# A change to a kernel

A Trainium2 kernel in Tile. Each change is traced through the code before it is run; then its result is given, and at the end why.

## The inputs

From the reference program:

~~~python
D_MODEL = 1024
BATCH = 1
SEQ = 256
DEPTH = 2
HEAD_DIM = 64
D_MIX = D_MODEL
D_FF = 2752
EPS = 1e-6
NEG_INF = -1e30
BLOCK = 128
CONV_CH = D_MODEL // 2
CONV_WIDTH = 31
SWA_Q_HEADS = (D_MIX - CONV_CH) // HEAD_DIM
SWA_KV_HEADS = 2
SWA_GROUP = SWA_Q_HEADS // SWA_KV_HEADS
SWA_WINDOW = 128
EVEN_IN = 2 * CONV_CH + (SWA_Q_HEADS + 2 * SWA_KV_HEADS) * HEAD_DIM
DIL_HEADS = 8
DIL_PAIRS = ((128, 1), (512, 4), (2048, 16))
POOL_CH = D_MIX - DIL_HEADS * HEAD_DIM
POOL_SIZES = (2, 4, 8, 16)
POOL_GROUP = POOL_CH // len(POOL_SIZES)
ODD_IN = 3 * DIL_HEADS * HEAD_DIM + POOL_CH
N_EVEN = (DEPTH + 1) // 2
N_ODD = DEPTH // 2
kernel_name = "hybrid_conv_swa_dilated_pool_macaron"
_drawn_inputs = setup_inputs
def setup_inputs(seed: int = 0) -> dict:
    key = jax.random.key(seed)
    ks = jax.random.split(key, 24)
    def nrm(k, shape, scale):
        return scale * jax.random.normal(k, shape, jnp.float32)
    return {
        "x": nrm(ks[0], (BATCH, SEQ, D_MODEL), 1.0),
        "norm_g": 1.0 + nrm(ks[1], (DEPTH, 3, D_MODEL), 0.05),
        "ffn_w_gate": nrm(ks[2], (DEPTH, 2, D_MODEL, D_FF), D_MODEL ** -0.5),
        "ffn_w_up": nrm(ks[3], (DEPTH, 2, D_MODEL, D_FF), D_MODEL ** -0.5),
        "ffn_w_down": nrm(ks[4], (DEPTH, 2, D_FF, D_MODEL), D_FF ** -0.5),
        "ev_w_in": nrm(ks[5], (N_EVEN, D_MODEL, EVEN_IN), D_MODEL ** -0.5),
        "ev_w_out": nrm(ks[6], (N_EVEN, D_MIX, D_MODEL), D_MIX ** -0.5),
        "ev_conv_w": nrm(ks[7], (N_EVEN, CONV_WIDTH, CONV_CH), CONV_WIDTH ** -0.5),
        "ev_conv_b": nrm(ks[8], (N_EVEN, CONV_CH), 0.02),
        "ev_ln_g": 1.0 + nrm(ks[9], (N_EVEN, CONV_CH), 0.05),
        "ev_ln_b": nrm(ks[10], (N_EVEN, CONV_CH), 0.02),
        "ev_q_norm_g": 1.0 + nrm(ks[11], (N_EVEN, HEAD_DIM), 0.05),
        "ev_k_norm_g": 1.0 + nrm(ks[12], (N_EVEN, HEAD_DIM), 0.05),
        "ev_sinks": nrm(ks[13], (N_EVEN, SWA_Q_HEADS), 0.5),
        "od_w_in": nrm(ks[14], (N_ODD, D_MODEL, ODD_IN), D_MODEL ** -0.5),
        "od_w_out": nrm(ks[15], (N_ODD, D_MIX, D_MODEL), D_MIX ** -0.5),
        "od_q_norm_g": 1.0 + nrm(ks[16], (N_ODD, HEAD_DIM), 0.05),
        "od_k_norm_g": 1.0 + nrm(ks[17], (N_ODD, HEAD_DIM), 0.05),
        "od_pool_w": nrm(ks[18], (N_ODD, len(POOL_SIZES), POOL_GROUP, POOL_GROUP), POOL_GROUP ** -0.5),
        "od_pool_scale": 1.0 + nrm(ks[19], (N_ODD, POOL_CH), 0.05),
    }
def setup_inputs(seed=0):
    import zlib
    import numpy as np
    out = dict(_drawn_inputs(seed))
    spreads = {}
    factors = {'ev_conv_b': 3.124,
     'ev_ln_b': 6.3,
     'ev_q_norm_g': 8.0,
     'ev_k_norm_g': 8.0,
     'ev_sinks': 28.922,
     'od_q_norm_g': 8.0,
     'od_k_norm_g': 8.0,
     'od_pool_scale': 3.209}
    for name, (base, spread) in spreads.items():
        noise = np.random.default_rng([zlib.crc32(name.encode()), seed]).standard_normal(out[name].shape)
        drawn = base * np.exp(spread * noise) if base else spread * noise
        out[name] = __import__('jax').numpy.asarray(drawn.astype(out[name].dtype))
    for name, factor in factors.items():
        out[name] = (out[name] * factor).astype(out[name].dtype)
    return out
~~~

## The kernel

This version passes the check below.

~~~python
from contextlib import ExitStack
from functools import partial
from itertools import islice
import concourse.bass as bass
import concourse.tile as tile
from concourse import mybir
from concourse._compat import with_exitstack
F32 = mybir.dt.float32
F32R = mybir.dt.float32r
I32 = mybir.dt.int32
AF = mybir.ActivationFunctionType
ALU = mybir.AluOpType
AX = mybir.AxisListType
PSUM = bass.MemoryType.PSUM
EPS = 1e-6
NEG = -1e30
LOW = -3.0e38
D = 1024
S = 256
FF = 2752
TAPS = 31
PAD = TAPS - 1
POOLS = (2, 4, 8, 16)
WB = 4
LAG = 2
CUT = 2
PRIO = 400
PADB = 16
@with_exitstack
def tile_trunk(ctx: ExitStack, tc: tile.TileContext, x, norm_g, w_gate, w_up, w_down,
               ev_in, ev_out, conv_w, conv_b, ln_g, ln_b, ev_qg, ev_kg, sinks,
               od_in, od_out, od_qg, od_kg, pool_w, pool_scale,
               c_ident, c_even, c_odd, c_band, out):
    nc = tc.nc
    const = ctx.enter_context(tc.tile_pool(name="const", bufs=1))
    raws = ctx.enter_context(tc.tile_pool(name="raws", bufs=3))
    splits = ctx.enter_context(tc.tile_pool(name="splits", bufs=WB))
    acts = ctx.enter_context(tc.tile_pool(name="acts", bufs=1))
    work = ctx.enter_context(tc.tile_pool(name="work", bufs=1))
    small = ctx.enter_context(tc.tile_pool(name="small", bufs=2))
    psum = ctx.enter_context(tc.tile_pool(name="psum", bufs=1, space=PSUM))
    def slot(name, half="h"):
        return acts.tile([128, 512], F32, name=name, tag="st" + half, bufs=12)
    def bank(name):
        return psum.tile([128, 512], F32, name=name, tag="mm", bufs=4)
    def sbank(name):
        return psum.tile([128, 512], F32, name=name, tag="sc", bufs=2)
    def tbank(name):
        return psum.tile([128, 512], F32, name=name, tag="tr", bufs=2)
    def nat(name):
        return work.tile([128, 512], F32, name=name, tag="nat", bufs=8)
    def sm(name, n):
        return small.tile([128, n], F32, name=name, tag=f"s{n}", bufs=8 if n < 8 else 3)
    ident = const.tile([128, 128], F32, name="ident")
    nc.gpsimd.dma_start(out=ident, in_=c_ident)
    vec_n = nat("vec_n")[:48, 0:128]
    nc.scalar.dma_start(out=vec_n, in_=norm_g.rearrange("l n (c p) -> (l n c) p", p=128))
    xs = [[const.tile([128, 512], F32, name=f"x{t}{d}") for d in range(2)] for t in range(2)]
    for d in range(2):
        for t in range(2):
            nc.sync.dma_start(out=xs[t][d], in_=x[0, t * 128:(t + 1) * 128, d * 512:(d + 1) * 512])
    vec_o = nat("vec_o")[:20, 0:128]
    vec_c = nat("vec_c")[:124, 0:128]
    sink_b = const.tile([128, 8], F32, name="sink_b")
    m_even = const.tile([128, 256], F32, name="m_even")
    m_odd = const.tile([128, 256], F32, name="m_odd")
    pw = const.tile([128, 4, 128], F32, name="pw")
    def columns(src, rows, name):
        ps = tbank("ps_" + name)
        nc.tensor.transpose(ps[:, :rows], src, ident[:rows, :rows])
        dst = const.tile([128, rows], F32, name=name)
        nc.vector.tensor_copy(dst, ps[:, :rows])
        return dst
    g_n = columns(vec_n, 48, "g_n")
    plan = []
    def add_unit(shape, parts):
        plan.append((shape, parts))
    def ffn_units(l, f):
        for fg in range(5):
            for w in (w_gate, w_up):
                for kh in range(2):
                    add_unit((4, 512), [(0, 128, slice(0, 512),
                             w[l, f, kh * 512:(kh + 1) * 512, fg * 512:(fg + 1) * 512])])
        for kh in range(2):
            add_unit((4, 384), [
                (0, 128, slice(192 * i, 192 * i + 192), w[l, f, kh * 512:(kh + 1) * 512, 2560:2752])
                for i, w in enumerate((w_gate, w_up))])
        for d in range(2):
            for fg in range(5):
                add_unit((4, 512), [(0, 128, slice(0, 512),
                         w_down[l, f, fg * 512:(fg + 1) * 512, d * 512:(d + 1) * 512])])
            add_unit((2, 512), [("tail", 0, slice(0, 512), w_down[l, f, 2560:2752, d * 512:(d + 1) * 512])])
    def in_units(w, cuts):
        for cut in cuts:
            for kh in range(2):
                parts, at = [], 0
                for c0, n in cut:
                    parts.append((0, 128, slice(at, at + n), w[0, kh * 512:(kh + 1) * 512, c0:c0 + n]))
                    at += n
                add_unit((4, at), parts)
    def out_units(w, permuted):
        for kh in (1, 0):
            for d in range(2):
                ws = w[0, kh * 512:(kh + 1) * 512, d * 512:(d + 1) * 512]
                if kh and permuted:
                    add_unit((4, 512), [(64 * s, 64 * s + 64, slice(0, 512), ws[s * 256:(s + 1) * 256])
                                        for s in range(2)])
                else:
                    add_unit((4, 512), [(0, 128, slice(0, 512), ws)])
    EV_CUTS = (((512, 256), (0, 256)), ((768, 256), (256, 256)), ((1024, 512),), ((1536, 256),))
    OD_CUTS = (((0, 512),), ((512, 512),), ((1024, 512),), ((1536, 512),))
    ffn_units(0, 0)
    ev0 = len(plan)
    in_units(ev_in, EV_CUTS)
    out_units(ev_out, True)
    ffn_units(0, 1)
    ffn_units(1, 0)
    od0 = len(plan)
    in_units(od_in, OD_CUTS)
    out_units(od_out, False)
    ffn_units(1, 1)
    on_pool = set(range(od0 + 10, od0 + 15))
    ready = []
    cursor = [0]
    def prepare(n):
        while len(ready) < min(n, len(plan)):
            run(unit())
    def unit():
        i = len(ready)
        steps = []
        (kc, cols), parts = plan[i]
        raw = raws.tile([128, 4, 512], F32, name="raw")
        hi = splits.tile([128, 4, 512], F32R, name="hi", tag="hi")
        lo = splits.tile([128, 4, 512], F32R, name="lo", tag="lo")
        tail = parts[0][0] == "tail"
        sub = nc.gpsimd if i in on_pool else nc.vector
        cut = 1 if i < 2 else CUT
        pieces = [(k, k + cut) for k in range(0, kc, cut)]
        if not tail:
            for k0, k1 in [(0, kc)] if i >= 2 else pieces:
                for p0, p1, cs, src in parts:
                    nc.sync.dma_start(out=raw[p0:p1, k0:k1, cs],
                                      in_=src.rearrange("(c p) n -> p c n", p=p1 - p0)[:, k0:k1])
            for k0, k1 in [(0, kc)] if i in on_pool else pieces:
                r, h, o = (w[:, k0:k1, :cols] for w in (raw, hi, lo))
                steps.append(partial(nc.scalar.activation, h, r, AF.Copy))
                steps.append(partial(sub.tensor_tensor, o, r, h.bitcast(F32), op=ALU.subtract))
        else:
            src = parts[0][3]
            nc.sync.dma_start(out=raw[:, 0], in_=src[0:128])
            for p in (0, 64):
                nc.sync.dma_start(out=raw[p:p + 64, 1], in_=src[128:192])
            steps.append(partial(nc.scalar.activation, hi[:, 0:2], raw[:, 0:2], AF.Copy))
            steps.append(partial(sub.tensor_tensor, lo[:, 0:2], raw[:, 0:2], hi[:, 0:2].bitcast(F32),
                                 op=ALU.subtract))
        ready.append((hi, lo))
        return steps
    def take():
        prepare(cursor[0] + WB)
        cursor[0] += 1
        return ready[cursor[0] - 1]
    def product(ps, lh, ll, hi, lo, cols, chunks, start, stop):
        for f in products(ps, lh, ll, hi, lo, cols, chunks, start, stop):
            f()
    def products(ps, lh, ll, hi, lo, cols, chunks, start, stop):
        seq = []
        for pn, k in chunks:
            seq += [(lh[:, k], hi[:, k, :cols])]
            if pn == 128:
                seq += [(ll[:, k], hi[:, k, :cols])]
        for pn, k in chunks:
            seq += [(lh[:pn, k], lo[:pn, k, :cols])]
        return [partial(nc.tensor.matmul, ps[:, :cols], a, b, start=start and i == 0, stop=stop and i == len(seq) - 1)
                for i, (a, b) in enumerate(seq)]
    FULL = [(128, k) for k in range(4)]
    def split_tile(*args, **kw):
        pair, steps = split_steps(*args, **kw)
        run(steps)
        return pair
    def split_steps(src, name, gain=None, tag="st", bufs=12):
        steps = []
        hi = acts.tile([128, 4, 128], F32R, name=name + "h", tag=tag + "h", bufs=bufs)
        lo = acts.tile([128, 4, 128], F32R, name=name + "l", tag=tag + "l", bufs=bufs)
        if gain is not None:
            xg = work.tile([128, 4, 128], F32, name="xg", tag="nat", bufs=8)
            steps.append(partial(nc.vector.tensor_tensor, xg, src, gain.unsqueeze(2).to_broadcast([128, 4, 128]),
                                 op=ALU.mult))
            src = xg
        steps.append(partial(nc.scalar.activation, hi, src, AF.Copy))
        steps.append(partial(nc.vector.tensor_tensor, lo, src, hi.bitcast(F32), op=ALU.subtract))
        return (hi, lo), steps
    def transposed(src, n=4, name="pt"):
        ps = tbank(name)
        for j in range(n):
            nc.tensor.transpose(ps[:, j * 128:(j + 1) * 128], src[:, j * 128:(j + 1) * 128], ident)
        return ps.rearrange("p (c q) -> p c q", c=4)
    def inv_sqrt(ss, scale, n, eng=nc.vector):
        v, a, r = sm("nv", n), sm("na", n), sm("nr", n)
        y = small.tile([128, n], I32, name="ny", tag=f"y{n}", bufs=2)
        eng.tensor_scalar(v, ss, scale, EPS, op0=ALU.mult, op1=ALU.add)
        eng.tensor_scalar(y, v.bitcast(I32), -0.5, float(0x5F3759DF), op0=ALU.mult, op1=ALU.add)
        eng.tensor_scalar(v, v, -0.5, None, op0=ALU.mult)
        cur = y.bitcast(F32)
        for i in range(3):
            eng.tensor_tensor(a, cur, cur, op=ALU.mult)
            eng.tensor_tensor(a, a, v, op=ALU.mult)
            if eng is nc.vector:
                eng.scalar_tensor_tensor(r, a, 1.5, cur, op0=ALU.add, op1=ALU.mult)
            else:
                eng.tensor_scalar(a, a, 1.5, None, op0=ALU.add)
                eng.tensor_tensor(r, cur, a, op=ALU.mult)
            cur = r
        return r
    def norm_split(n, t, d, xt):
        ts = slice(t * 128, t * 128 + 128)
        src, gain = transposed(xs[t][d]), g_n[:, n * 8 + 4 * d:n * 8 + 4 * d + 4]
        xg = work.tile([128, 4, 128], F32, name="xg", tag="nat", bufs=8)
        hi, lo = xt[:, 0, :, ts], xt[:, 1, :, ts]
        return [partial(nc.vector.tensor_tensor, xg, src, gain.unsqueeze(2).to_broadcast([128, 4, 128]), op=ALU.mult),
                partial(nc.scalar.activation, hi, xg, AF.Copy),
                partial(nc.vector.tensor_tensor, lo, xg, hi.bitcast(F32), op=ALU.subtract)]
    def norm_square(t, d, ss):
        nc.scalar.activation(nat("junk"), xs[t][d], AF.Square, accum_out=ss[:, 2 * t + d:2 * t + d + 1])
    def rstd_of(ss, eng):
        s2 = sm("s2", 2)
        sv = ss.rearrange("p (t d) -> p t d", d=2)
        eng.tensor_tensor(s2, sv[:, :, 0], sv[:, :, 1], op=ALU.add)
        r = inv_sqrt(s2, 1.0 / D, 2, eng)
        return [r[:, t:t + 1] for t in range(2)]
    class Norm:
        def __init__(self, n):
            self.n, self.ss, self.xt = n, sm("ss", 4), {}
        def steps(self, t, d):
            if d not in self.xt:
                self.xt[d] = acts.tile([128, 2, 4, S], F32R, name="xt", tag="xt", bufs=2)
            return norm_split(self.n, t, d, self.xt[d])
        def part(self, t, d):
            run(self.steps(t, d))
            norm_square(t, d, self.ss)
        def finish(self, eng=nc.gpsimd):
            self.r = rstd_of(self.ss, eng)
        def parities(self):
            ps = tbank("rT")
            for t in range(2):
                nc.tensor.transpose(ps[:, t * 128:t * 128 + 128], self.r[t].to_broadcast([128, 128]), ident)
            rp, junk = sm("rp", 2), nat("junk")
            for r in range(2):
                nc.vector.tensor_tensor(junk[:, 0:128], ps[:, r:S:2], ident, op=ALU.mult)
                nc.vector.tensor_reduce(rp[:, r:r + 1], junk[:, 0:128], axis=AX.X, op=ALU.add)
            return rp
    HALVES = [slice(t * 128, t * 128 + 128) for t in range(2)]
    PARITY = [slice(r, S, 2) for r in range(2)]
    def projects(xp, cols, tokens=HALVES):
        ps = [bank(f"pj{t}") for t in range(2)]
        def steps():
            for kh in range(2):
                hi, lo = take()
                for t in range(2):
                    h, l = (xp.xt[kh][:, i, :, tokens[t]] for i in range(2))
                    yield from products(ps[t], h, l, hi, lo, cols, FULL, kh == 0, kh == 1)
        return ps, steps()
    def project(xp, cols):
        ps, steps = projects(xp, cols)
        run(steps)
        return ps
    def run(steps, n=None):
        if isinstance(steps, list):
            for _ in range(len(steps) if n is None else min(n, len(steps))):
                steps.pop(0)()
        else:
            for f in islice(steps, n):
                f()
    def warm(func, src):
        t = sm("warm", 1)
        nc.scalar.activation(t, src, func)
    def ffn(xp, nxt, then=None):
        hts = [[None, None] for _ in range(6)]
        for fg in range(6):
            n = 512 if fg < 5 else 192
            if fg < 5:
                g = project(xp, 512)
                gs = [g[t] for t in range(2)]
            else:
                g = project(xp, 384)
                gs = [g[t][:, :192] for t in range(2)]
            sg = []
            for t in range(2):
                s = nat("sg")
                nc.scalar.activation(s[:, :n], gs[t], AF.Silu, scale=xp.r[t])
                sg.append(s)
            if fg == 5 and then is not None:
                warm(then, s[:, 0:1])
            us = project(xp, 512) if fg < 5 else [g[t][:, 192:384] for t in range(2)]
            for t in range(2):
                h = nat("h")
                nc.vector.scalar_tensor_tensor(h[:, :n], us[t] if fg == 5 else us[t][:, :], xp.r[t], sg[t][:, :n],
                                               op0=ALU.mult, op1=ALU.mult)
                if fg < 5:
                    hts[fg][t] = split_tile(transposed(h), "ht")
                else:
                    nc.vector.tensor_copy(h[:, 192:256], h[:, 128:192])
                    ps = transposed(h, 2)
                    hi = acts.tile([128, 4, 128], F32R, name="hth", tag="sth", bufs=12)
                    lo = acts.tile([128, 4, 128], F32R, name="htl", tag="stl", bufs=12)
                    nc.scalar.activation(hi[:, 0:1], ps[:, 0:1], AF.Copy)
                    nc.scalar.activation(hi[:64, 1], ps[:64, 1], AF.Copy)
                    nc.scalar.activation(lo[64:, 1], ps[64:, 1], AF.Copy)
                    nc.vector.tensor_tensor(lo[:, 0], ps[:, 0], hi[:, 0].bitcast(F32), op=ALU.subtract)
                    nc.vector.tensor_tensor(hi[64:, 1], ps[64:, 1], lo[64:, 1].bitcast(F32), op=ALU.subtract)
                    hts[fg][t] = (hi, lo)
        for d in range(2):
            ys = [bank(f"y{t}") for t in range(2)]
            for fg in range(6):
                hi, lo = take()
                chunks = FULL if fg < 5 else [(128, 0), (64, 1)]
                for t in range(2):
                    h, l = hts[fg][t]
                    product(ys[t], h, l, hi, lo, 512, chunks, fg == 0, fg == 5)
            for t in range(2):
                with tc.high_priority(offset=PRIO):
                    nc.vector.scalar_tensor_tensor(xs[t][d], ys[t], 0.5, xs[t][d], op0=ALU.mult, op1=ALU.add)
                after(nxt, t, d)
    def after(nxt, t, d):
        with tc.high_priority(offset=PRIO):
            after_(nxt, t, d)
    def after_(nxt, t, d):
        if nxt is None:
            nc.sync.dma_start(out=out[0, t * 128:(t + 1) * 128, d * 512:(d + 1) * 512], in_=xs[t][d])
        else:
            nxt.part(t, d)
            if t == 1 and d == 1:
                nxt.finish()
    def head_sums(ps, r, heads, ss, name):
        n = heads * 64
        q, sq = nat(name), nat("sq")
        nc.scalar.activation(sq[:, :n], ps[:, :n], AF.Square, scale=r)
        nc.scalar.activation(q[:, :n], ps[:, :n], AF.Copy, scale=r)
        nc.vector.tensor_reduce(ss, sq[:, :n].rearrange("p (h e) -> p h e", e=64), axis=AX.X, op=ALU.add)
        return q
    def head_norm(q, rh, heads, paired=False):
        n = heads * 64
        if not paired:
            v = q[:, :n].rearrange("p (h e) -> p h e", e=64)
            nc.vector.tensor_tensor(v, v, rh.unsqueeze(2).to_broadcast([128, heads, 64]), op=ALU.mult)
            return q
        qn = nat("qn")
        v = q.rearrange("p (s c e) -> p s c e", s=2, e=64)
        w = qn.rearrange("p (c s e) -> p s c e", s=2, e=64)
        for s in range(2):
            nc.vector.tensor_tensor(w[:, s], v[:, s], rh[:, 4 * s:4 * s + 4].unsqueeze(2).to_broadcast([128, 4, 64]),
                                    op=ALU.mult)
        return qn
    def attention(qT, vn, kchunk, vcol, mask, first, fill, last=lambda nm: None):
        nm = work.tile([128, 8, 2], F32, name="nm", tag="nm", bufs=1)
        ls = work.tile([128, 8, 2], F32, name="ls", tag="ls", bufs=1)
        os_ = [bank(f"o{t}") for t in range(2)]
        p, pT = {}, {}
        def scores(i):
            c, s = divmod(i, 2)
            pr, cq = slice(64 * s, 64 * s + 64), slice(c * 128, (c + 1) * 128)
            sc = sbank("sc")
            kk = kchunk(c)[pr]
            nc.tensor.matmul(sc[:, 0:256], qT[1][pr, cq], kk, start=True, stop=True)
            nc.tensor.matmul(sc[:, 256:384], qT[0][pr, cq], kk[:, 0:128], start=True, stop=True)
            p[i] = work.tile([128, 384], F32, name="p", tag="p", bufs=4)
            init = -LOW if first is None else first(c, s)
            for t, ks, m in ((1, slice(0, 256), mask), (0, slice(256, 384), mask[:, 128:256])):
                nc.vector.tensor_tensor_reduce(p[i][:, ks], sc[:, ks], m, -1.0, init, ALU.add, ALU.min,
                                               nm[:, i, t:t + 1])
            for t, ks in ((1, slice(0, 256)), (0, slice(256, 384))):
                nc.scalar.activation(p[i][:, ks], p[i][:, ks], AF.Exp, bias=nm[:, i, t:t + 1], scale=-1.0,
                                     accum_out=ls[:, i, t:t + 1])
        def turn(i):
            ps = tbank("pp")
            for j in range(3):
                nc.tensor.transpose(ps[:, j * 128:(j + 1) * 128], p[i][:, j * 128:(j + 1) * 128], ident)
            pT[i] = work.tile([128, 3, 128], F32, name="pT", tag="pT", bufs=3)
            nc.scalar.activation(pT[i], ps[:, 0:384].rearrange("p (c q) -> p c q", c=3), AF.Copy)
        def values(i):
            oc, vc = slice(64 * i, 64 * i + 64), vcol(*divmod(i, 2))
            nc.tensor.matmul(os_[1][:, oc], pT[i][:, 0], vn[0][:, vc], start=True, stop=False)
            nc.tensor.matmul(os_[1][:, oc], pT[i][:, 1], vn[1][:, vc], start=False, stop=True)
            nc.tensor.matmul(os_[0][:, oc], pT[i][:, 2], vn[0][:, vc], start=True, stop=True)
        for i in range(8 + LAG + 1):
            if i < 8:
                scores(i)
            if 0 <= i - LAG < 8:
                turn(i - LAG)
            if 0 <= i - LAG - 1 < 8:
                values(i - LAG - 1)
            fill(i)
            if i == 7:
                last(nm)
        return os_, nm, ls
    def attention_out(os_, ls, fill=lambda t: None):
        rl = work.tile([128, 8, 2], F32, name="rl", tag="rl", bufs=1)
        nc.vector.reciprocal(rl, ls)
        on = []
        for t in range(2):
            on.append(nat("on"))
            nc.vector.tensor_tensor(on[t].rearrange("p (h e) -> p h e", e=64),
                                    os_[t].rearrange("p (h e) -> p h e", e=64),
                                    rl[:, :, t:t + 1].to_broadcast([128, 8, 64]), op=ALU.mult)
        pts = [transposed(on[t]) for t in range(2)]
        res = []
        for t in range(2):
            fill(t)
            res.append(split_tile(pts[t], "ot"))
        return res
    def mixer_banks():
        return [[bank(f"m{t}{d}") for d in range(2)] for t in range(2)]
    def mixer_first(ys, src):
        for d in range(2):
            hi, lo = take()
            for t in range(2):
                yield from products(ys[t][d], *src[t], hi, lo, 512, FULL, True, False)
    def mixer_last(ys, src, nxt):
        units = [take() for d in range(2)]
        n = 4 // len(src[0])
        todo = []
        for j in range(len(src[0])):
            last = j == len(src[0]) - 1
            for d in range(2):
                hi, lo = units[d]
                for t in range(2):
                    h, l = src[t][j]
                    ks = slice(n * j, n * j + n)
                    product(ys[t][d], h, l, hi[:, ks], lo[:, ks], 512, FULL[:n], False, last)
                    if last:
                        run(todo, len(todo) - 1)
                        nc.vector.tensor_tensor(xs[t][d], ys[t][d], xs[t][d], op=ALU.add)
                        todo.append(partial(after, nxt, t, d))
        return todo
    def q_to_T(qn, gain, dst):
        nc.scalar.activation(dst.rearrange("p (c q) -> p c q", c=4), transposed(qn, 4, "pq"), AF.Copy, scale=gain)
    def k_to_T(kn, gain, n, dst, t):
        ps = transposed(kn, n, "pk")
        for j in range((n + 1) // 2):
            m = min(2, n)
            nc.scalar.activation(dst[j].rearrange("p (c t q) -> p c t q", c=2, t=2)[:, :m, t],
                                 ps[:, 2 * j:2 * j + m], AF.Copy, scale=gain)
    def even_mixer(xp, nxt):
        gv = project(xp, 512)
        with tc.manual_schedule(engines={mybir.EngineType.DVE, mybir.EngineType.PE}):
            todo = even_rest(xp, nxt, gv)
        run(todo)
    def even_rest(xp, nxt, gv):
        uT = [slot("uT") for _ in range(2)]
        vT = [slot("vT", "l").rearrange("p (g q) -> p g q", g=2) for _ in range(2)]
        for c in range(2):
            nc.gpsimd.memset(uT[c][:, 0:PAD], 0.0)
            nc.gpsimd.memset(vT[c][:, :, 0:PADB], 0.0)
        wT = []
        for g in range(4):
            for h in range(4):
                w = slot("wT", "hl"[h % 2]).rearrange("p (j c) -> p j c", c=64)
                nc.gpsimd.tensor_tensor(w, eye2.unsqueeze(1).to_broadcast([128, 8, 64]),
                                        taps2[:, g, 8 * h:8 * h + 8].unsqueeze(2).to_broadcast([128, 8, 64]), op=ALU.mult)
                wT.append(w)
        acc = [work.tile([128, S], F32, name=f"acc{c}", tag=f"acc{c}", bufs=1) for c in range(2)]
        def dve_tap(c, k):
            w = cw[:, k * 4 + c:k * 4 + c + 1]
            src = uT[c][:, k:k + S]
            if k:
                nc.vector.scalar_tensor_tensor(acc[c], src, w, acc[c], op0=ALU.mult, op1=ALU.add)
            else:
                nc.vector.tensor_scalar(acc[c], src, w, vo[:, c:c + 1], op0=ALU.mult, op1=ALU.add)
        def pe_conv():
            pc = sbank("pc")
            for g in range(4):
                for q in range(16):
                    w = wT[4 * g + q // 4][:, 2 * (q % 4):2 * (q % 4) + 2].rearrange("p i c -> p (i c)")
                    yield partial(nc.tensor.matmul, pc[:, g * 128:(g + 1) * 128], w,
                                  vT[g // 2][:, g % 2, q + 1:q + 129], start=q == 0, stop=q == 15)
            for g in range(4):
                yield partial(nc.scalar.activation, cv[:, g], pc[:, g * 128:(g + 1) * 128], AF.Identity,
                              bias=bias2[:, g:g + 1])
        cv = work.tile([128, 4, 128], F32, name="cv", tag="cv", bufs=1)
        taps = [partial(dve_tap, c, k) for k in range(TAPS) for c in range(2)]
        conv = pe_conv()
        def gated(ps, r, dst):
            sg = nat("sg")
            nc.scalar.activation(sg[:, :256], ps[:, 0:256], AF.Sigmoid, scale=r)
            v = [w.rearrange("p (g c) -> p g c", c=64) for w in (ps[:, 256:], sg[:, :256])]
            nc.vector.scalar_tensor_tensor(dst, v[0], r, v[1], op0=ALU.mult, op1=ALU.mult)
        rp = xp.parities()
        u = [nat("u") for t in range(2)]
        for t in range(2):
            gated(gv[t], xp.r[t], u[t][:, :256].rearrange("p (g c) -> p g c", c=64))
        gv, steps = projects(xp, 512, PARITY)
        for t in range(2):
            run(steps, 9)
            pt = transposed(u[t], 2)
            for c in range(2):
                nc.scalar.activation(uT[c][:, PAD + t * 128:PAD + (t + 1) * 128], pt[:, c], AF.Copy)
        run(steps, 6)
        run(taps, 6)
        run(steps)
        run(taps, 8)
        u2 = nat("u2").rearrange("p (g r c) -> p g r c", g=4, r=2)
        for t in range(2):
            gated(gv[t], rp[:, t:t + 1], u2[:, :, t])
        qps, steps = projects(xp, 512)
        run(steps, 12)
        pt = transposed(u2.rearrange("p g r c -> p (g r c)"))
        for j in range(2):
            nc.scalar.activation(vT[j][:, :, PADB:PADB + 128], pt[:, 2 * j:2 * j + 2], AF.Copy)
        run(steps, 12)
        run(taps, 7)
        run(steps)
        run(taps, 6)
        hs = work.tile([128, 20], F32, name="hs", tag="hs", bufs=1)
        qns = [head_sums(qps[t], xp.r[t], 8, hs[:, 8 * t:8 * t + 8], "q") for t in range(2)]
        run(taps, 4)
        kps = project(xp, 256)
        run(taps, 3)
        kns = [head_sums(kps[t], xp.r[t], 2, hs[:, 16 + 2 * t:18 + 2 * t], "k") for t in range(2)]
        rh = inv_sqrt(hs, 1.0 / 64, 20)
        run(conv, 20)
        vn = []
        kT = work.tile([128, 512], F32, name="kT0", tag="kT0", bufs=1)
        qT = [slot("qT", "l") for t in range(2)]
        kns = [head_norm(kns[t], rh[:, 16 + 2 * t:18 + 2 * t], 2) for t in range(2)]
        qns = [head_norm(qns[t], rh[:, 8 * t:8 * t + 8], 8, paired=True) for t in range(2)]
        for t in range(2):
            k_to_T(kns[t], vo[:, 17:18], 1, [kT], t)
        for t in range(2):
            q_to_T(qns[t], gq_e, qT[t])
        for t in range(2):
            v = work.tile([128, 512], F32, name="vn", tag="vn", bufs=2)
            nc.scalar.activation(v[:, :128], kps[t][:, 128:256], AF.Copy, scale=xp.r[t])
            vn.append(v)
        run(conv, 8)
        run(taps, 4)
        def fill(i):
            run(taps, 3)
            run(conv, 6 if i < 3 else 3)
        es = work.tile([128, 8, 2], F32, name="es", tag="es", bufs=1)
        def sink_terms(nm):
            nc.vector.tensor_tensor(es.rearrange("p (c s) t -> p c s t", s=2),
                                    sink_b.rearrange("p (s c) -> p c s", s=2).unsqueeze(3).to_broadcast([128, 4, 2, 2]),
                                    nm.rearrange("p (c s) t -> p c s t", s=2), op=ALU.add)
        os_, nm, ls = attention(qT, vn, lambda c: kT[:, 0:256], lambda c, s: slice(64 * s, 64 * s + 64), m_even,
                                lambda c, s: sink_n[:, 4 * s + c:4 * s + c + 1], fill, sink_terms)
        nc.scalar.activation(es, es, AF.Exp)
        warm(AF.Silu, es[:, 0, 0:1])
        nc.vector.tensor_tensor(ls, ls, es, op=ALU.add)
        run(taps)
        run(conv)
        cps = [sbank("cn") for j in range(2)]
        for r in range(2):
            for c in range(2):
                nc.tensor.transpose(cps[0][:, r * 256 + c * 128:r * 256 + (c + 1) * 128], acc[c][:, PARITY[r]], ident)
        back = cps[1].rearrange("p (i g c) -> p g i c", i=2, g=4)
        for g in range(4):
            nc.tensor.transpose(back[:, g], cv[:, g], ident)
        of = [[cps[0][:, r * 256:(r + 1) * 256], cps[1][:, (1 - r) * 256:(2 - r) * 256]] for r in range(2)]
        o = attention_out(os_, ls)
        st, mv = sm("st", 24), sm("mv", 4)
        for r in range(2):
            for j in range(2):
                nc.vector.bn_stats(st[:, 12 * r + 6 * j:12 * r + 6 * j + 6], of[r][j])
            nc.vector.bn_aggr(mv[:, 2 * r:2 * r + 2], st[:, 12 * r:12 * r + 12])
        r_ = inv_sqrt(mv.rearrange("p (t m) -> p t m", m=2)[:, :, 1], 1.0, 2)
        ys = mixer_banks()
        steps = mixer_first(ys, o)
        run(steps, 20)
        yn = [nat("yn") for r in range(2)]
        for j in range(2):
            for r in range(2):
                nc.vector.tensor_scalar(yn[r][:, j * 256:(j + 1) * 256], of[r][j], mv[:, 2 * r:2 * r + 1], r_[:, r:r + 1],
                                        op0=ALU.subtract, op1=ALU.mult)
        us = [[], []]
        for j in range(2):
            run(steps, 6)
            ps = tbank("yt")
            for c in range(2):
                for r in range(2):
                    nc.tensor.transpose(ps[:, c * 256 + r * 128:c * 256 + r * 128 + 128],
                                        yn[r][:, (2 * j + c) * 128:(2 * j + c + 1) * 128], ident)
            ua = work.tile([128, 2, S], F32, name="ua", tag="nat", bufs=8)
            for c in range(2):
                k = 2 * j + c
                nc.scalar.activation(ua[:, c].rearrange("p (b r) -> p r b", r=2),
                                     ps[:, c * 256:(c + 1) * 256].rearrange("p (r b) -> p r b", r=2),
                                     AF.Silu, scale=vo[:, 4 + k:5 + k], bias=vo[:, 8 + k:9 + k])
            hi, lo = (acts.tile([128, 2, S], F32R, name="ut" + n, tag="st" + n, bufs=12) for n in "hl")
            nc.scalar.activation(hi, ua, AF.Copy)
            nc.vector.tensor_tensor(lo, ua, hi.bitcast(F32), op=ALU.subtract)
            for t in range(2):
                us[t].append([w[:, :, HALVES[t]] for w in (hi, lo)])
        run(steps)
        return mixer_last(ys, us, nxt)
    def odd_mixer(xp, nxt):
        qT, kT = [slot("qT") for t in range(2)], [slot("kT", "l") for j in range(2)]
        band = [slot("band", "hl"[gi % 2])[:, 0:384] for gi in range(4)]
        for gi in range(4):
            nc.gpsimd.dma_start(out=band[gi], in_=c_band[:, gi])
        qk = []
        for name in "qk":
            ps = project(xp, 512)
            ss = work.tile([128, 16], F32, name="hs" + name, tag="hs" + name, bufs=1)
            ns = [head_sums(ps[t], xp.r[t], 8, ss[:, 8 * t:8 * t + 8], name) for t in range(2)]
            rh = inv_sqrt(ss, 1.0 / 64, 16, nc.gpsimd)
            qk.append([head_norm(ns[t], rh[:, 8 * t:8 * t + 8], 8) for t in range(2)])
        for t in range(2):
            q_to_T(qk[0][t], gq_o, qT[t])
        for t in range(2):
            k_to_T(qk[1][t], vo[:, 19:20], 4, kT, t)
        vps = project(xp, 512)
        vn = []
        for t in range(2):
            v = work.tile([128, 512], F32, name="vn", tag="vn", bufs=2)
            nc.scalar.activation(v, vps[t], AF.Copy, scale=xp.r[t])
            vn.append(v)
        ups, steps = projects(xp, 512)
        os_, nm, ls = attention(qT, vn, lambda c: kT[c // 2][:, (c % 2) * 256:(c % 2) * 256 + 256],
                                lambda c, s: slice((2 * c + s) * 64, (2 * c + s) * 64 + 64), m_odd, None,
                                lambda i: run(steps, 6))
        run(steps)
        un = []
        for t in range(2):
            u = nat("un")
            nc.scalar.activation(u, ups[t], AF.Copy, scale=xp.r[t])
            un.append(u)
        us = [[acts.tile([128, 4, 128], F32R, name=f"pu{t}{i}", tag="sth" if i == 0 else "stl", bufs=12)
               for i in range(2)] for t in range(2)]
        for gi in range(4):
            gs = slice(gi * 128, (gi + 1) * 128)
            ps = sbank("pp")
            nc.tensor.matmul(ps[:, 0:256], un[0][:, gs], band[gi][:, 0:256], start=True, stop=False)
            nc.tensor.matmul(ps[:, 128:256], un[1][:, gs], band[gi][:, 256:384], start=False, stop=True)
            pl = work.tile([128, 256], F32, name="pl", tag="pl", bufs=2)
            nc.scalar.activation(pl, ps[:, 0:256], AF.Copy)
            p2 = sbank("p2")
            nc.tensor.matmul(p2[:, 0:256], pw[:, gi], pl, start=True, stop=True)
            sc = vo[:, 12 + gi:13 + gi]
            for t in range(2):
                h, l = us[t]
                src = p2[:, t * 128:(t + 1) * 128]
                nc.scalar.activation(h[:, gi], src, AF.Copy, scale=sc)
                nc.vector.scalar_tensor_tensor(l[:, gi], src, sc, h[:, gi].bitcast(F32), op0=ALU.mult,
                                               op1=ALU.subtract)
        o = attention_out(os_, ls)
        ys = mixer_banks()
        run(mixer_first(ys, us))
        run(mixer_last(ys, [[p] for p in o], nxt))
    n0 = Norm(0)
    with tc.manual_schedule(engines={mybir.EngineType.DVE, mybir.EngineType.Activation}):
        warm(AF.Silu, ident[:, 0:1])
        units = [unit(), unit()]
        xp = [n0.steps(t, 0) for t in range(2)]
        for i in range(3):
            run(xp[0], 1)
            run(xp[1], 1)
        run(units[0], 4)
        xp = [n0.steps(t, 1) for t in range(2)]
        for t in range(2):
            run(xp[t], 1)
            run(units[0], 2)
        for i in range(2):
            for t in range(2):
                run(xp[t], 1)
        run(units[1])
        for d in range(2):
            for t in range(2):
                norm_square(t, d, n0.ss)
        n0.finish(nc.vector)
    q = nc.gpsimd
    for i, v in enumerate((conv_b, ln_g, ln_b, pool_scale)):
        q.dma_start(out=vec_o[4 * i:4 * i + 4, :], in_=v[0].rearrange("(c p) -> c p", p=128))
    for i, v in enumerate((ev_qg, ev_kg, od_qg, od_kg)):
        for h in range(2):
            q.dma_start(out=vec_o[16 + i:17 + i, h * 64:(h + 1) * 64], in_=v)
    q.dma_start(out=vec_c, in_=conv_w[0].rearrange("k (c p) -> (k c) p", p=128))
    q.dma_start(out=sink_b, in_=sinks.to_broadcast([128, 8]))
    nc.sync.dma_start(out=m_even, in_=c_even)
    nc.sync.dma_start(out=m_odd, in_=c_odd)
    nc.sync.dma_start(out=pw, in_=pool_w[0].rearrange("g i o -> i g o"))
    vo = columns(vec_o, 20, "vo")
    cw = columns(vec_c, 124, "cw")
    sink_n = const.tile([128, 8], F32, name="sink_n")
    nc.vector.tensor_scalar(sink_n, sink_b, -1.0, None, op0=ALU.mult)
    gq_e = const.tile([128, 1], F32, name="gq_e")
    gq_o = const.tile([128, 1], F32, name="gq_o")
    nc.vector.tensor_scalar(gq_e, vo[:, 16:17], 0.125, None, op0=ALU.mult)
    nc.vector.tensor_scalar(gq_o, vo[:, 18:19], 0.125, None, op0=ALU.mult)
    eye2 = const.tile([128, 64], F32, name="eye2")
    nc.vector.tensor_tensor(eye2, ident[:, 0:64], ident[:, 64:128], op=ALU.add)
    taps2 = const.tile([128, 4, 32], F32, name="taps2")
    bias2 = const.tile([128, 4], F32, name="bias2")
    nc.vector.memset(taps2, 0.0)
    for g in range(4):
        rows, c = slice(g % 2 * 64, g % 2 * 64 + 64), 2 + g // 2
        for r in range(2):
            to = slice(r * 64, r * 64 + 64)
            nc.vector.tensor_copy(taps2[to, g, 1 - r:32 - r], cw[rows].rearrange("p (k c) -> p k c", c=4)[:, :, c])
            nc.vector.tensor_copy(bias2[to, g:g + 1], vo[rows, c:c + 1])
    phases = [(0, partial(ffn, then=AF.Sigmoid)), (1, even_mixer), (2, ffn), (3, partial(ffn, then=AF.Exp)), (4, odd_mixer),
              (5, ffn)]
    cur = n0
    for n, f in phases:
        nxt = Norm(n + 1) if n < 5 else None
        f(cur, nxt)
        cur = nxt
def _constants():
    import numpy as np
    qi = np.arange(128)[:, None]
    kj = np.arange(256)[None, :]
    dist = qi + 128 - kj
    even = np.where((dist >= 0) & (dist <= 127), 0.0, NEG).astype(np.float32)
    count = (((dist >= 0) & (dist <= 128)).astype(np.int64) + ((dist >= 0) & (dist % 4 == 0))
             + ((dist >= 0) & (dist % 16 == 0)))
    odd = np.where(count > 0, np.log(np.maximum(count, 1)), NEG).astype(np.float32)
    band = np.zeros((128, 4, 384), np.float32)
    s = np.arange(128)[:, None]
    for i, w in enumerate(POOLS):
        t = np.arange(256)[None, :]
        d = t - s
        b = np.where((d >= 0) & (d < w), 1.0 / np.minimum(t + 1, w), 0.0) - (d == 0)
        band[:, i, :256] = b
        d = np.arange(128)[None, :] - s
        band[:, i, 256:] = np.where((d >= 0) & (d < w), 1.0 / w, 0.0) - (d == 0)
    return {"ident": np.eye(128, dtype=np.float32), "even": even, "odd": odd, "band": band}
_INS = ["x", "norm_g", "ffn_w_gate", "ffn_w_up", "ffn_w_down", "ev_w_in", "ev_w_out", "ev_conv_w", "ev_conv_b",
        "ev_ln_g", "ev_ln_b", "ev_q_norm_g", "ev_k_norm_g", "ev_sinks", "od_w_in", "od_w_out", "od_q_norm_g",
        "od_k_norm_g", "od_pool_w", "od_pool_scale"]
_OUTS = [((1, 256, 1024), "float32")]
def kernel(**inputs):
    import numpy as _np
    import concourse.bacc as _bacc
    import concourse.tile as _tile
    from concourse import mybir as _mybir
    from concourse.bass_utils import run_bass_kernel_spmd as _run
    nc = _bacc.Bacc("TRN2", target_bir_lowering=False, num_devices=1)
    arrays, args = {}, []
    given = [(name, inputs[name]) for name in _INS] + list(_constants().items())
    for name, a in given:
        a = _np.ascontiguousarray(a)
        arrays[f"in_{name}_dram"] = a
        args.append(nc.dram_tensor(f"in_{name}_dram", a.shape, _mybir.dt.from_np(a.dtype), kind="ExternalInput").ap())
    for i, (shape, dtype) in enumerate(_OUTS):
        dt = _mybir.dt.from_np(_np.dtype(dtype))
        args.append(nc.dram_tensor(f"out_{i}_dram", shape, dt, kind="ExternalOutput").ap())
    with _tile.TileContext(nc, schedule_with_timeline_sim=True) as tc:
        tile_trunk(tc, *args)
    r = _run(nc, [arrays], core_ids=[0])
    got = tuple(r.results[0][f"out_{i}_dram"] for i in range(len(_OUTS)))
    return got[0]
~~~

## The check

Each version is built for the chip and then run in the instruction-level simulator with its race detector on. The run must end, and the outputs must be finite and agree with the reference within bounds. A version can fail by a data race, a semaphore race, a deadlock, NaN or inf, wrong values, a read of memory that it has not written, or a refusal by the build. The simulator fills memory that was never written with NaN and refuses most reads of bytes that still belong to an earlier tile. Tile gives a tile its slot at its first write; tiles of one tag take their slots in the order in which the code first writes them, while other ready work may be reordered; a deadlock over slots is found when the kernel is built.

## Change 1, to the kernel above

~~~diff
--- before.py
+++ after.py
@@ -107,7 +107,7 @@
                                         for s in range(2)])
                 else:
                     add_unit((4, 512), [(0, 128, slice(0, 512), ws)])
-    EV_CUTS = (((512, 256), (0, 256)), ((768, 256), (256, 256)), ((1024, 512),), ((1536, 256),))
+    EV_CUTS = (((512, 256), (0, 256)), ((1024, 512),), ((1536, 256),), ((768, 256), (256, 256)))
     OD_CUTS = (((0, 512),), ((512, 512),), ((1024, 512),), ((1536, 512),))
     ffn_units(0, 0)
     ev0 = len(plan)
@@ -155,8 +155,8 @@
                                  op=ALU.subtract))
         ready.append((hi, lo))
         return steps
-    def take():
-        prepare(cursor[0] + WB)
+    def take(ahead=WB):
+        prepare(cursor[0] + ahead)
         cursor[0] += 1
         return ready[cursor[0] - 1]
     def product(ps, lh, ll, hi, lo, cols, chunks, start, stop):
@@ -329,7 +329,7 @@
         else:
             nxt.part(t, d)
             if t == 1 and d == 1:
-                nxt.finish()
+                nxt.finish(nc.vector if nxt.n == 1 else nc.gpsimd)
     def head_sums(ps, r, heads, ss, name):
         n = heads * 64
         q, sq = nat(name), nat("sq")
@@ -392,7 +392,7 @@
             if i == 7:
                 last(nm)
         return os_, nm, ls
-    def attention_out(os_, ls, fill=lambda t: None):
+    def attention_out(os_, ls, fill=lambda t: None, first=lambda: None):
         rl = work.tile([128, 8, 2], F32, name="rl", tag="rl", bufs=1)
         nc.vector.reciprocal(rl, ls)
         on = []
@@ -401,6 +401,7 @@
             nc.vector.tensor_tensor(on[t].rearrange("p (h e) -> p h e", e=64),
                                     os_[t].rearrange("p (h e) -> p h e", e=64),
                                     rl[:, :, t:t + 1].to_broadcast([128, 8, 64]), op=ALU.mult)
+        first()
         pts = [transposed(on[t]) for t in range(2)]
         res = []
         for t in range(2):
@@ -415,21 +416,18 @@
             for t in range(2):
                 yield from products(ys[t][d], *src[t], hi, lo, 512, FULL, True, False)
     def mixer_last(ys, src, nxt):
-        units = [take() for d in range(2)]
         n = 4 // len(src[0])
         todo = []
-        for j in range(len(src[0])):
-            last = j == len(src[0]) - 1
-            for d in range(2):
-                hi, lo = units[d]
-                for t in range(2):
-                    h, l = src[t][j]
+        for d in range(2):
+            hi, lo = take(WB - 1)
+            for t in range(2):
+                for j, (h, l) in enumerate(src[t]):
                     ks = slice(n * j, n * j + n)
-                    product(ys[t][d], h, l, hi[:, ks], lo[:, ks], 512, FULL[:n], False, last)
-                    if last:
-                        run(todo, len(todo) - 1)
-                        nc.vector.tensor_tensor(xs[t][d], ys[t][d], xs[t][d], op=ALU.add)
-                        todo.append(partial(after, nxt, t, d))
+                    product(ys[t][d], h, l, hi[:, ks], lo[:, ks], 512, FULL[:n], False, j == len(src[t]) - 1)
+                run(todo)
+                nc.vector.tensor_tensor(xs[t][d], ys[t][d], xs[t][d], op=ALU.add)
+                todo.append(partial(after, nxt, t, d))
+            prepare(cursor[0] + WB - 1)
         return todo
     def q_to_T(qn, gain, dst):
         nc.scalar.activation(dst.rearrange("p (c q) -> p c q", c=4), transposed(qn, 4, "pq"), AF.Copy, scale=gain)
@@ -466,7 +464,7 @@
             else:
                 nc.vector.tensor_scalar(acc[c], src, w, vo[:, c:c + 1], op0=ALU.mult, op1=ALU.add)
         def pe_conv():
-            pc = sbank("pc")
+            pc = bank("pc")
             for g in range(4):
                 for q in range(16):
                     w = wT[4 * g + q // 4][:, 2 * (q % 4):2 * (q % 4) + 2].rearrange("p i c -> p (i c)")
@@ -483,58 +481,59 @@
             nc.scalar.activation(sg[:, :256], ps[:, 0:256], AF.Sigmoid, scale=r)
             v = [w.rearrange("p (g c) -> p g c", c=64) for w in (ps[:, 256:], sg[:, :256])]
             nc.vector.scalar_tensor_tensor(dst, v[0], r, v[1], op0=ALU.mult, op1=ALU.mult)
-        rp = xp.parities()
         u = [nat("u") for t in range(2)]
         for t in range(2):
             gated(gv[t], xp.r[t], u[t][:, :256].rearrange("p (g c) -> p g c", c=64))
-        gv, steps = projects(xp, 512, PARITY)
+        qps, steps = projects(xp, 512)
         for t in range(2):
             run(steps, 9)
             pt = transposed(u[t], 2)
             for c in range(2):
                 nc.scalar.activation(uT[c][:, PAD + t * 128:PAD + (t + 1) * 128], pt[:, c], AF.Copy)
         run(steps, 6)
-        run(taps, 6)
-        run(steps)
-        run(taps, 8)
-        u2 = nat("u2").rearrange("p (g r c) -> p g r c", g=4, r=2)
-        for t in range(2):
-            gated(gv[t], rp[:, t:t + 1], u2[:, :, t])
-        qps, steps = projects(xp, 512)
-        run(steps, 12)
-        pt = transposed(u2.rearrange("p g r c -> p (g r c)"))
-        for j in range(2):
-            nc.scalar.activation(vT[j][:, :, PADB:PADB + 128], pt[:, 2 * j:2 * j + 2], AF.Copy)
-        run(steps, 12)
-        run(taps, 7)
+        run(taps, 4)
         run(steps)
         run(taps, 6)
         hs = work.tile([128, 20], F32, name="hs", tag="hs", bufs=1)
+        kps, steps = projects(xp, 256)
+        run(steps, 24)
         qns = [head_sums(qps[t], xp.r[t], 8, hs[:, 8 * t:8 * t + 8], "q") for t in range(2)]
-        run(taps, 4)
-        kps = project(xp, 256)
-        run(taps, 3)
+        run(steps)
+        run(taps, 2)
+        gv, steps = projects(xp, 512, PARITY)
+        run(steps, 8)
         kns = [head_sums(kps[t], xp.r[t], 2, hs[:, 16 + 2 * t:18 + 2 * t], "k") for t in range(2)]
+        vn = []
+        for t in range(2):
+            v = work.tile([128, 512], F32, name="vn", tag="vn", bufs=2)
+            nc.scalar.activation(v[:, :128], kps[t][:, 128:256], AF.Copy, scale=xp.r[t])
+            vn.append(v)
         rh = inv_sqrt(hs, 1.0 / 64, 20)
-        run(conv, 20)
-        vn = []
         kT = work.tile([128, 512], F32, name="kT0", tag="kT0", bufs=1)
         qT = [slot("qT", "l") for t in range(2)]
         kns = [head_norm(kns[t], rh[:, 16 + 2 * t:18 + 2 * t], 2) for t in range(2)]
         qns = [head_norm(qns[t], rh[:, 8 * t:8 * t + 8], 8, paired=True) for t in range(2)]
+        run(steps, 16)
+        rp = xp.parities()
+        run(taps, 6)
+        run(steps, 12)
         for t in range(2):
             k_to_T(kns[t], vo[:, 17:18], 1, [kT], t)
         for t in range(2):
             q_to_T(qns[t], gq_e, qT[t])
-        for t in range(2):
-            v = work.tile([128, 512], F32, name="vn", tag="vn", bufs=2)
-            nc.scalar.activation(v[:, :128], kps[t][:, 128:256], AF.Copy, scale=xp.r[t])
-            vn.append(v)
-        run(conv, 8)
-        run(taps, 4)
+        run(steps)
+        u2 = nat("u2").rearrange("p (g r c) -> p g r c", g=4, r=2)
         def fill(i):
-            run(taps, 3)
-            run(conv, 6 if i < 3 else 3)
+            if i == 0:
+                for r in range(2):
+                    gated(gv[r], rp[:, r:r + 1], u2[:, :, r])
+            elif i == 2:
+                pt = transposed(u2.rearrange("p g r c -> p (g r c)"))
+                for j in range(2):
+                    nc.scalar.activation(vT[j][:, :, PADB:PADB + 128], pt[:, 2 * j:2 * j + 2], AF.Copy)
+            elif i > 2:
+                run(conv, 7)
+            run(taps, 5)
         es = work.tile([128, 8, 2], F32, name="es", tag="es", bufs=1)
         def sink_terms(nm):
             nc.vector.tensor_tensor(es.rearrange("p (c s) t -> p c s t", s=2),
@@ -545,8 +544,11 @@
         nc.scalar.activation(es, es, AF.Exp)
         warm(AF.Silu, es[:, 0, 0:1])
         nc.vector.tensor_tensor(ls, ls, es, op=ALU.add)
+        o = attention_out(os_, ls, first=lambda: run(conv))
         run(taps)
-        run(conv)
+        ys = mixer_banks()
+        steps = mixer_first(ys, o)
+        run(steps, 4)
         cps = [sbank("cn") for j in range(2)]
         for r in range(2):
             for c in range(2):
@@ -555,24 +557,20 @@
         for g in range(4):
             nc.tensor.transpose(back[:, g], cv[:, g], ident)
         of = [[cps[0][:, r * 256:(r + 1) * 256], cps[1][:, (1 - r) * 256:(2 - r) * 256]] for r in range(2)]
-        o = attention_out(os_, ls)
         st, mv = sm("st", 24), sm("mv", 4)
         for r in range(2):
             for j in range(2):
                 nc.vector.bn_stats(st[:, 12 * r + 6 * j:12 * r + 6 * j + 6], of[r][j])
             nc.vector.bn_aggr(mv[:, 2 * r:2 * r + 2], st[:, 12 * r:12 * r + 12])
         r_ = inv_sqrt(mv.rearrange("p (t m) -> p t m", m=2)[:, :, 1], 1.0, 2)
-        ys = mixer_banks()
-        steps = mixer_first(ys, o)
-        run(steps, 20)
         yn = [nat("yn") for r in range(2)]
         for j in range(2):
             for r in range(2):
                 nc.vector.tensor_scalar(yn[r][:, j * 256:(j + 1) * 256], of[r][j], mv[:, 2 * r:2 * r + 1], r_[:, r:r + 1],
                                         op0=ALU.subtract, op1=ALU.mult)
+        run(steps, 28)
         us = [[], []]
         for j in range(2):
-            run(steps, 6)
             ps = tbank("yt")
             for c in range(2):
                 for r in range(2):
@@ -589,6 +587,7 @@
             nc.vector.tensor_tensor(lo, ua, hi.bitcast(F32), op=ALU.subtract)
             for t in range(2):
                 us[t].append([w[:, :, HALVES[t]] for w in (hi, lo)])
+            run(steps, 6)
         run(steps)
         return mixer_last(ys, us, nxt)
     def odd_mixer(xp, nxt):
~~~

### Trace

1. Hunks, in order.
- `EV_CUTS`: order becomes value/gate A, q (512), kv (256), value/gate B.
- `take(ahead=WB)`: prefetch depth becomes a parameter (tags `hi`, `lo`, 4 slots each).
- `after_`: Norm 1 finishes on `nc.vector`.
- `attention_out`: a `first()` hook sits between the `on` products and their transposes.
- `mixer_last`: loops d, t, j; takes one unit per d; calls `prepare` after each d.
- `pc` moves from tag `sc` (2 banks) to `mm` (4 banks).
- `even_rest`: projections become q, kv, parity-gated; `vn`, `rp`, `u2`, conv and LayerNorm move; `fill` now does the gating, the `vT` transposes and conv.

2. Does each `take` get its own weights? Units leave `plan` strictly in order. The first `project(xp, 512)` takes cut 0. Then `qps, steps = projects(xp, 512)` takes (1024,512), `projects(xp, 256)` takes (1536,256), and `projects(xp, 512, PARITY)` takes (768,256),(256,256). In the last, columns 0:256 are the gate, as `gated` reads `ps[:, 0:256]`. The widths 512, 256 and 512 equal `cols`. Order and widths agree.

3. Do lazy generators overlap two takes? One kh gives 2 x 12 = 24 products. For q: 9+9+6 = 24, then `run(steps)` empties it. For kv: 24, then the rest. For parity: 8+16 = 24, 12, then the rest before attention. The `take()` for kh 1 runs only when product 25 is asked for. Each generator is therefore exhausted before the next one starts.

4. Split slots, 4 per half, with DVE and PE held to program order by `manual_schedule`. A default `take` at cursor c prepares unit c+3, which reuses the slot of unit c-1; by step 3 the matmuls of c-1 are already written, so no cycle arises there.

For the mixer, call the out units c..c+3. `mixer_first` takes c and c+1, leaving c..c+4 ready. `take(WB - 1)` at cursor c+2 asks for c+5 units: nothing new. After d=0, `prepare(cursor[0] + WB - 1)` asks for c+6, so unit c+5 reuses the slot of c+1, whose products ended at `run(steps)`. After d=1, unit c+6 reuses c+2, consumed in d=0. The next phase's `take` makes c+7, reusing c+3, already consumed. For its split slot, the subtract of every new unit waits for earlier PE work.

5. `mixer_last` arithmetic. `out_units` emits kh=1 d0,d1, then kh=0 d0,d1; the new loop takes kh=0 d0 then d1. In the even mixer `src[t]` has 2 pairs, n=2, `ks` 0:2 and 2:4. In the odd mixer it has one pair, n=4. `start` is False and `stop` falls on the last j, continuing the group that `mixer_first` started in the same bank. Is a residual skipped? `run(todo)` executes (0,0), (1,0), (0,1) before successive adds; (1,1) is returned and run by both callers. All four happen after their own add.

6. `mm` banks. The first gv holds two, q the other two. kv needs the first gv's banks: their sigmoid and DVE products are written before q's projection. Parity gv's first write, `run(steps, 8)`, needs q's banks, and both `head_sums` readers of `qps` precede it. At i=3 `values(0)` first writes o1 and o0; kv was last read by the `vn` copies, before attention. Then `fill(3)` starts conv, and `pc` takes a third bank, since parity gv was last read in `fill(0)`. At most four are live. `mixer_banks` needs all four: o is freed by the `on` products, and `pc` by the four Identity activations drained in `first()`, both before `run(steps, 4)`. That closes the slot-cycle question.

7. Conv count. There are 64 matmuls and 4 activations, 68 steps. `fill` runs 7 at i=3..10, 56 in all; `first=lambda: run(conv)` runs the last 12. `cv` is written before `nc.tensor.transpose(back[:, g], cv[:, g], ident)`. Does a `start` in shared bank `pc` harm a partial sum? The Trainium skill's PSUM page says a first matmul clears written bits over the whole bank in the quadrants touched, leaving the data. Groups g run one after the other, each finished after q=15, and the interleaved matmuls target other banks.

8. `vT` before conv: columns 0:16 come from the memset and 16:144 from `fill(2)`. Conv reads `q + 1:q + 129`, at most 144, from i=3. `u2` is fully written in `fill(0)`: r=0 and r=1 each give [128,4,64]. `rp` is set before attention. The closure's `gv` is the parity pair by then.

9. Taps: 62 in total. Before attention 4+6+2+6 = 18; `fill` offers 55, so all are issued by i=8, and `run` clamps at the list length. The first taps follow both `uT` copies. `acc` is complete before its transposes.

10. Other tags.
- `sc`: scores now have both banks; the two `cn` tiles follow the last scores and are freed by `bn_stats` and the `yn` operations.
- `tr`: u0, u1, rT, two k, two q, then pp with `pt` at i=2; each consumer is written next to it, and rT's DVE readers are written before the k transposes.
- `nat` (8): the peak is near q0, q1, k0, k1, qn0, qn1; `u2` and a `sg` come after the q and k transposes.
- `stl` (12): vT 2 + wT 8 + qT 2 fill it; the two `ot` low tiles need a release, supplied by `qT` (last read in `scores(7)`) and by conv, drained before. `sth`: uT 2 + wT 8 + 2 = 12, and the `ut` tiles follow conv and taps.

11. Moved reads. `hs` columns 0:16 come from the q sums and 16:20 from the k sums, both before `inv_sqrt`. `vn` is written before `values`. `kT` columns 0:256 are written by both t. Norm 1 on `nc.vector` uses the path `n0.finish(nc.vector)` already takes, on SBUF operands. LayerNorm reads `of` after both `cps` are filled. `mixer_first` has 48 steps: 4+28+6+6, then 4. All new operands stay in SBUF or PSUM for Vector, Scalar and Tensor; GpSimd gains no PSUM operand.

12. Weighing. No fault survived. The riskiest access is `pc` in the `mm` pool, which shares four banks with o and the mixer sums under an in-order PE; `first=lambda: run(conv)`, ahead of `ys = mixer_banks()`, closes it. The split prefetch in `mixer_last` comes next, closed by the slot order of step 4. The forecast is a pass, with residual risk in slot scheduling at build.

Verdict before the run: it passes the check (chance of passing: 88 in 100).

### Result

The version passed the check.

## Why change 1 passed

A near version read memory that it had not written, or went out of bounds:

~~~text
RuntimeError: Attempt to read data for sbuf tensor vT_1650 (id: 229) accessed memory that's potentially conflicting with
  - htl_403 (line 183, id: 70)
~~~

From that version to this one:

~~~diff
--- before.py
+++ after.py
@@ -532,6 +532,6 @@
                 for j in range(2):
                     nc.scalar.activation(vT[j][:, :, PADB:PADB + 128], pt[:, 2 * j:2 * j + 2], AF.Copy)
-            elif i < 10:
-                run(conv, 6)
+            elif i > 2:
+                run(conv, 7)
             run(taps, 5)
         es = work.tile([128, 8, 2], F32, name="es", tag="es", bufs=1)
~~~

The most fragile place is the order of conv and `vT` inside `fill`. The change moves the copies into `vT[j][:, :, PADB:PADB + 128]` to `elif i == 2`. Before that, only the memset of columns 0:16 has written `vT`. Each conv matmul reads `vT[g // 2][:, g % 2, q + 1:q + 129]`, so even q=0 reads columns 1:129, almost all of them from the later copies.

`elif i > 2:` keeps it right. Conv starts at i=3, after both copies are written in the code, and Tile orders each read behind the write that it sees. Seven steps at i=3..10 make 56, and `first=lambda: run(conv)` issues the remaining 12 of 68.

The near version had `elif i < 10:` with `run(conv, 6)`. With i=0 and i=2 taken by earlier branches, it also ran at i=1. Those six matmuls, g=0 and q=0..5, read `vT[0]` before its copies existed. The message fits: a read of `vT_1650` meets bytes of `htl_403`, an earlier tile of the same tag `stl`. The message does not name the reading instruction, but the conv matmuls are the only instructions in the code that read `vT`. The deciding rule, refusal of bytes that still belong to an earlier tile, comes from the stated check and the message.

On a chip. No chip run of this version is shown, and a pass in the simulator leaves that open.

The trace in hindsight. The forecast was right. Step 8 decided it: `vT` columns 16:144 come from `fill(2)`, and conv reads from i=3, the point on which the near version failed. Step 7's counts hold on recount: 64 + 4 = 68 steps, 8 x 7 = 56, 12 left. Step 9's 18 and 55 against 62 taps hold, as do step 11's 48 products and step 4's slot reuse. Step 12 ranked `pc` in the `mm` banks as riskiest; the run shows a nearer break at `vT`, which step 8 had already closed. The pass settles the remaining doubt about slot scheduling at build, for this version in the simulator.

To carry over. When a producer and its lazily issued consumer are both moved into one indexed callback, list which trips each branch really takes, including an early trip that a loose `elif` lets through, and check that every byte read has been written by then, in the order of the code.
